# Moving the softmax scaling of the last prompt head's score blocks from the Scalar engine to GpSimd

A Trainium2 kernel in raw Bass, reviewed for correctness before it was run.

## The reference

~~~python
import jax
import jax.numpy as jnp
from jax import lax
import numpy as np
D_MODEL = 1024
BATCH = 1
SEQ = 512
DEPTH = 2
DEC_BATCH = 8
DEC_SEQ = 8
PAST_LEN = 512
PAGE_SIZE = 128
HEAD_DIM = 64
N_ATTN_HEADS = 8
D_ATTN = N_ATTN_HEADS * HEAD_DIM
D_CONV = D_MODEL - D_ATTN
D_MIX = D_ATTN + D_CONV
D_IN = 3 * D_ATTN + 2 * D_CONV
CONV_WIDTH = 31
CONV_HIST = CONV_WIDTH - 1
DIL_PAIRS = ((128, 1), (512, 4), (2048, 16))
WINDOW_MAX = max(w for w, _ in DIL_PAIRS)
QBLOCK = 128
ROT_DIM = HEAD_DIM // 4
ROPE_THETA = 500000.0
D_FF = -(-8 * D_MODEL // (3 * 256)) * 256
DN_ALPHA = (2 * DEPTH) ** 0.25
DN_BETA = (8 * DEPTH) ** -0.25
LN_EPS = 1e-5
NEG_INF = -1e30
kernel_name = 'hymba_dilated_conformer_decoder_step'
def _layernorm(x, g, b):
    xf = x.astype(jnp.float32)
    mu = jnp.mean(xf, axis=-1, keepdims=True)
    var = jnp.mean(jnp.square(xf - mu), axis=-1, keepdims=True)
    y = (xf - mu) * lax.rsqrt(var + LN_EPS)
    return (y * g.astype(jnp.float32) + b.astype(jnp.float32)).astype(x.dtype)
def _rmsnorm(x, g):
    xf = x.astype(jnp.float32)
    y = xf * lax.rsqrt(jnp.mean(jnp.square(xf), axis=-1, keepdims=True) + LN_EPS)
    return (y * g.astype(jnp.float32)).astype(x.dtype)
def _rope(x, pos):
    half = ROT_DIM // 2
    inv_freq = jnp.power(ROPE_THETA, -jnp.arange(half, dtype=jnp.float32) * 2.0 / ROT_DIM)
    ang = pos.astype(jnp.float32)[:, None] * inv_freq[None, :]
    cos = jnp.cos(ang)[None, :, None, :]
    sin = jnp.sin(ang)[None, :, None, :]
    xf = x.astype(jnp.float32)
    x1 = xf[..., :half]
    x2 = xf[..., half:ROT_DIM]
    out = jnp.concatenate([x1 * cos - x2 * sin, x2 * cos + x1 * sin, xf[..., ROT_DIM:]], axis=-1)
    return out.astype(x.dtype)
def _band_attention(q, k, v, w_sub):
    n, l, h, dh = q.shape
    nb = -(-l // QBLOCK)
    lp = nb * QBLOCK
    pad = lp - l
    qb = jnp.pad(q, ((0, 0), (0, pad), (0, 0), (0, 0))).reshape(n, nb, QBLOCK, h, dh)
    def key_blocks(t):
        tp = jnp.pad(t, ((0, 0), (QBLOCK, pad), (0, 0), (0, 0))).reshape(n, nb + 1, QBLOCK, h, dh)
        return jnp.concatenate([tp[:, :-1], tp[:, 1:]], axis=2)
    kb = key_blocks(k)
    vb = key_blocks(v)
    s = jnp.einsum('nbqhd,nbkhd->nbhqk', qb, kb, preferred_element_type=jnp.float32)
    blk = jnp.arange(nb)[:, None, None] * QBLOCK
    qpos = blk + jnp.arange(QBLOCK)[None, :, None]
    kpos = blk - QBLOCK + jnp.arange(2 * QBLOCK)[None, None, :]
    mask = (kpos >= 0) & (kpos <= qpos) & (kpos >= qpos - w_sub)
    s = jnp.where(mask[None, :, None], s, NEG_INF)
    lse = jax.nn.logsumexp(s, axis=-1)
    p = jnp.exp(s - lse[..., None])
    o = jnp.einsum('nbhqk,nbkhd->nbqhd', p.astype(vb.dtype), vb, preferred_element_type=jnp.float32)
    o = o.reshape(n, lp, h, dh)[:, :l]
    lse = lse.transpose(0, 1, 3, 2).reshape(n, lp, h)[:, :l]
    return o, lse
def _merge_dilations(outs, lses):
    wts = jax.nn.softmax(jnp.stack(lses, axis=0), axis=0)
    return jnp.sum(wts[..., None] * jnp.stack(outs, axis=0), axis=0)
def _by_residue(t, dil):
    b, s, h, dh = t.shape
    return t.reshape(b, s // dil, dil, h, dh).transpose(0, 2, 1, 3, 4).reshape(b * dil, s // dil, h, dh)
def _dilated_attention_prompt(q, k, v):
    b, s, h, dh = q.shape
    outs, lses = [], []
    for window, dil in DIL_PAIRS:
        l = s // dil
        o, lse = _band_attention(_by_residue(q, dil), _by_residue(k, dil), _by_residue(v, dil), window // dil)
        outs.append(o.reshape(b, dil, l, h, dh).transpose(0, 2, 1, 3, 4).reshape(b, s, h, dh))
        lses.append(lse.reshape(b, dil, l, h).transpose(0, 2, 1, 3).reshape(b, s, h))
    return _merge_dilations(outs, lses)
def _dilated_attention_sample(q, k_all, v_all):
    b, t, h, dh = q.shape
    buf = k_all.shape[1] - t
    outs, lses = [], []
    for window, dil in DIL_PAIRS:
        n_keys = window // dil + 1
        idx = buf + jnp.arange(t)[:, None] - dil * jnp.arange(n_keys)[None, :]
        valid = idx >= 0
        idx = jnp.maximum(idx, 0)
        kg = k_all[:, idx]
        vg = v_all[:, idx]
        s = jnp.einsum('bthd,btjhd->bthj', q, kg, preferred_element_type=jnp.float32)
        s = jnp.where(valid[None, :, None, :], s, NEG_INF)
        lse = jax.nn.logsumexp(s, axis=-1)
        p = jnp.exp(s - lse[..., None])
        outs.append(jnp.einsum('bthj,btjhd->bthd', p.astype(vg.dtype), vg, preferred_element_type=jnp.float32))
        lses.append(lse)
    return _merge_dilations(outs, lses)
def _dwconv_causal(u_hist, conv_w, conv_b):
    y = lax.conv_general_dilated(u_hist, conv_w[:, None, :], window_strides=(1,), padding='VALID',
                                 dimension_numbers=('NWC', 'WIO', 'NWC'), feature_group_count=D_CONV)
    return y + conv_b
def _mixer(h, pos, w_in, conv_w, conv_b, conv_ln_g, conv_ln_b, beta_attn, beta_conv, w_out, kv_past, conv_past):
    b, l, _ = h.shape
    z = h @ w_in
    q, k, v, g = jnp.split(z, [D_ATTN, 2 * D_ATTN, 3 * D_ATTN], axis=-1)
    q = _rope(q.reshape(b, l, N_ATTN_HEADS, HEAD_DIM), pos) * (HEAD_DIM ** -0.5)
    k = _rope(k.reshape(b, l, N_ATTN_HEADS, HEAD_DIM), pos)
    v = v.reshape(b, l, N_ATTN_HEADS, HEAD_DIM)
    if kv_past is None:
        o = _dilated_attention_prompt(q, k, v)
    else:
        k_all = jnp.concatenate([kv_past[0], k], axis=1)
        v_all = jnp.concatenate([kv_past[1], v], axis=1)
        o = _dilated_attention_sample(q, k_all, v_all)
    o = o.astype(h.dtype).reshape(b, l, D_ATTN)
    ga, gb = jnp.split(g, 2, axis=-1)
    u = ga * jax.nn.sigmoid(gb)
    if conv_past is None:
        u_hist = jnp.pad(u, ((0, 0), (CONV_HIST, 0), (0, 0)))
    else:
        u_hist = jnp.concatenate([conv_past, u], axis=1)
    cz = jax.nn.silu(_layernorm(_dwconv_causal(u_hist, conv_w, conv_b), conv_ln_g, conv_ln_b))
    merged = jnp.concatenate([_rmsnorm(o, beta_attn), _rmsnorm(cz, beta_conv)], axis=-1) @ w_out
    return merged, k, v, u_hist[:, -CONV_HIST:]
def _forward(x, c, pos, past_k, past_v, past_conv, params):
    (w_in, conv_w, conv_b, conv_ln_g, conv_ln_b, beta_attn, beta_conv, w_out,
     ln1_g, ln1_b, w_gate, w_up, w_down, ln2_g, ln2_b, w_ada, b_ada) = params
    new_k, new_v, new_conv = [], [], []
    for i in range(DEPTH):
        mod = jax.nn.silu(c) @ w_ada[i] + b_ada[i]
        sh1, sc1, g1, sh2, sc2, g2 = jnp.split(mod[:, None, :], 6, axis=-1)
        h = x * (1 + sc1) + sh1
        if past_k is None:
            kv_past, conv_past = None, None
        else:
            kv_past, conv_past = (past_k[i], past_v[i]), past_conv[i]
        mix, k, v, conv_state = _mixer(h, pos, w_in[i], conv_w[i], conv_b[i], conv_ln_g[i], conv_ln_b[i],
                                       beta_attn[i], beta_conv[i], w_out[i], kv_past, conv_past)
        x = _layernorm(DN_ALPHA * x + g1 * mix, ln1_g[i], ln1_b[i])
        h = x * (1 + sc2) + sh2
        f = (jax.nn.silu(h @ w_gate[i]) * (h @ w_up[i])) @ w_down[i]
        x = _layernorm(DN_ALPHA * x + g2 * f, ln2_g[i], ln2_b[i])
        if past_k is None:
            keep = min(WINDOW_MAX, x.shape[1])
            k = k[:, -keep:]
            v = v[:, -keep:]
        new_k.append(k)
        new_v.append(v)
        new_conv.append(conv_state)
    return x, jnp.stack(new_k), jnp.stack(new_v), jnp.stack(new_conv)
def setup_inputs(seed: int = 0) -> dict:
    key = jax.random.key(seed)
    ks = jax.random.split(key, 26)
    f32 = jnp.float32
    def nrm(k, shape, scale):
        return jax.random.normal(k, shape, f32) * scale
    buf = min(WINDOW_MAX, PAST_LEN)
    col_scale = jnp.ones((D_IN,), f32).at[2 * D_ATTN:3 * D_ATTN].set(DN_BETA)
    return {
        'x_prompt': nrm(ks[0], (BATCH, SEQ, D_MODEL), 1.0),
        'x_sample': nrm(ks[1], (DEC_BATCH, DEC_SEQ, D_MODEL), 1.0),
        'cache_k': nrm(ks[2], (DEPTH, DEC_BATCH, buf, N_ATTN_HEADS, HEAD_DIM), 1.0),
        'cache_v': nrm(ks[3], (DEPTH, DEC_BATCH, buf, N_ATTN_HEADS, HEAD_DIM), 1.0),
        'state_conv': nrm(ks[4], (DEPTH, DEC_BATCH, CONV_HIST, D_CONV), 0.5),
        'c_prompt': nrm(ks[5], (BATCH, D_MODEL), 1.0),
        'c_sample': nrm(ks[6], (DEC_BATCH, D_MODEL), 1.0),
        'w_in': nrm(ks[7], (DEPTH, D_MODEL, D_IN), D_MODEL ** -0.5) * col_scale,
        'conv_w': nrm(ks[8], (DEPTH, CONV_WIDTH, D_CONV), CONV_WIDTH ** -0.5),
        'conv_b': nrm(ks[9], (DEPTH, D_CONV), 0.02),
        'conv_ln_g': 1.0 + nrm(ks[10], (DEPTH, D_CONV), 0.05),
        'conv_ln_b': nrm(ks[11], (DEPTH, D_CONV), 0.02),
        'beta_attn': 1.0 + nrm(ks[12], (DEPTH, D_ATTN), 0.05),
        'beta_conv': 1.0 + nrm(ks[13], (DEPTH, D_CONV), 0.05),
        'w_out': nrm(ks[14], (DEPTH, D_MIX, D_MODEL), D_MIX ** -0.5 * DN_BETA),
        'ln1_g': 1.0 + nrm(ks[15], (DEPTH, D_MODEL), 0.05),
        'ln1_b': nrm(ks[16], (DEPTH, D_MODEL), 0.02),
        'w_gate': nrm(ks[17], (DEPTH, D_MODEL, D_FF), D_MODEL ** -0.5),
        'w_up': nrm(ks[18], (DEPTH, D_MODEL, D_FF), D_MODEL ** -0.5),
        'w_down': nrm(ks[19], (DEPTH, D_FF, D_MODEL), D_FF ** -0.5 * DN_BETA),
        'ln2_g': 1.0 + nrm(ks[20], (DEPTH, D_MODEL), 0.05),
        'ln2_b': nrm(ks[21], (DEPTH, D_MODEL), 0.02),
        'w_ada': nrm(ks[22], (DEPTH, D_MODEL, 6 * D_MODEL), 0.5 * D_MODEL ** -0.5),
        'b_ada': nrm(ks[23], (DEPTH, 6 * D_MODEL), 0.02),
    }
def reference(x_prompt, x_sample, cache_k, cache_v, state_conv, c_prompt, c_sample, w_in, conv_w, conv_b,
              conv_ln_g, conv_ln_b, beta_attn, beta_conv, w_out, ln1_g, ln1_b, w_gate, w_up, w_down,
              ln2_g, ln2_b, w_ada, b_ada):
    params = (w_in, conv_w, conv_b, conv_ln_g, conv_ln_b, beta_attn, beta_conv, w_out,
              ln1_g, ln1_b, w_gate, w_up, w_down, ln2_g, ln2_b, w_ada, b_ada)
    pos_prompt = jnp.arange(x_prompt.shape[1])
    pos_sample = PAST_LEN + jnp.arange(x_sample.shape[1])
    y_prompt, k_p, v_p, conv_p = _forward(x_prompt, c_prompt, pos_prompt, None, None, None, params)
    y_sample, k_s, v_s, conv_s = _forward(x_sample, c_sample, pos_sample, cache_k, cache_v, state_conv, params)
    return (y_prompt, y_sample, k_p, v_p, conv_p, k_s, v_s, conv_s)
_drawn_inputs = setup_inputs
def setup_inputs(seed=0):
    import zlib
    import numpy as np
    out = dict(_drawn_inputs(seed))
    spreads = {}
    factors = {'conv_b': 8.0, 'conv_ln_g': 8.0, 'conv_ln_b': 31.539, 'beta_attn': 8.0, 'beta_conv': 8.0}
    for name, (base, spread) in spreads.items():
        noise = np.random.default_rng([zlib.crc32(name.encode()), seed]).standard_normal(out[name].shape)
        drawn = base * np.exp(spread * noise) if base else spread * noise
        out[name] = jnp.asarray(drawn.astype(out[name].dtype))
    for name, factor in factors.items():
        out[name] = (out[name] * factor).astype(out[name].dtype)
    return out
~~~

## The kernel before

This version passed the check below.

Parts that the change does not touch are left out, as marked.

~~~python
from contextlib import ExitStack
import numpy as np
import concourse.bass as bass
from concourse import mybir
F32 = mybir.dt.float32
F32R = mybir.dt.float32r
ACT = mybir.ActivationFunctionType
ALU = mybir.AluOpType
P = 128
D = 1024
DEPTH = 2
SEQ = 512
NB, NT = 8, 8
NS = NB * NT
T = SEQ + NS
H = T // 2
HP_ = SEQ - H
KT = D // P
HD = 64
NH = 8
DA = NH * HD
CT = DA // P
FF = 2816
FT = FF // P
CW = 31
HIST = CW - 1
PAST = 512
NVEC = CT * CW + 5 * CT + 4 * KT
EPS = 1e-5
ALPHA = (2 * DEPTH) ** 0.25
SCALE = HD ** -0.5
NEG = -1e30
LAG = 2
HF = 3
MOST = 3.0e38
M_ORDER = [*range(4, 8), *range(4)]
QB = SEQ // P
UNIT = KT * P
NR, NW = 2, 3
N_IN, N_OUT, N_GU = 2 * CT + 3 * CT, KT, 2 * FT
DN_K = (8, 8, 6)
N_DN = KT * len(DN_K)
# ... lines 43 to 45 left out
UL = DN0 + N_DN
QKV0 = 2 * CT
Z_IN = 0
Z_OUT = Z_IN + N_IN // 2
Z_GU = Z_OUT + N_OUT // 2
Z_DN = Z_GU + N_GU // 2
ZL = Z_DN + KT // 2
NC_ = NB + 1
GW = 32
NG = P // GW
SECTIONS = 6 * DEPTH
QUAD = NG * 512
QUADS = 4 * SECTIONS
FIRST = 8
SH1, SC1, G1, SH2, SC2, G2 = range(6)
MOD_AT = [None, None, 0, 1, 2, 3, 4, 5, 0, 1, 2, 6]
ADA_BANK = (7, 7, 5, 7, 5, 7)
IN_QUADS = {8: 2, 9: 3, 10: 4, 11: 5, 12: 6, 13: 7, 14: 8, 15: 9}
OUT_QUADS = {16: (22, 3), 17: (22, 7), 18: (23, 3), 19: (23, 7), 20: (24, 3), 21: (24, 7), 22: (25, 3), 23: (25, 7)}
GU_QUAD0 = 24
DN_QUAD0 = GU_QUAD0 + FT
V_CW = 0
V_CB = V_CW + CT * CW
V_CG = V_CB + CT
V_CLB = V_CG + CT
V_BA = V_CLB + CT
V_BC = V_BA + CT
V_G1 = V_BC + CT
V_B1 = V_G1 + KT
V_G2 = V_B1 + KT
V_B2 = V_G2 + KT
E_OFF = [P * (q * (q + 1) // 2) for q in range(QB)]
E_ALL = P * QB * (QB + 1) // 2
PT_OFF = [0]
for _k in range(QB - 1):
    PT_OFF.append(PT_OFF[-1] + (QB - _k) * P)
SWAP = [i + 8 if i < 8 else i - 8 if i < 16 else i for i in range(32)]
KM = 5
CENTRED = ((0, 3), (3, 5), (5, 6), (6, 7), (7, 8))
NCEN = len(CENTRED)
TW, TG = 96, 6
PER = dict(h_f=2 * KT, hs_f=2 * KT, h_hi=2 * KT, h_lo=2 * KT, x_hat=2 * KT, ln_done=2 * KT,
           rope_done=2 * CT, vt_ps=2 * CT, vnat_ready=2 * CT, q_zero=1, qz_ready=2 * CT,
           s_ps=2 * QB * CT, s_free=2 * QB * CT, exp_ready=2 * QB * CT, rden_ready=CT, es_ready=2 * QB * CT,
           pt_ps=2 * QB * CT, pt_ready=2 * QB * CT, o_ps=CT, o_free=CT,
           ss_ps=CT, nms_ready=CT, exps_ready=CT, rdens_ready=CT, pts_ps=CT, pts_ready=2 * CT, os_ps=CT, os_ready=CT,
           ost_ps=CT, o_done=2 * CT, hist=16, hist_zero=1,
           conv_done=CT, c_sum=1, c_mean=1, c_cent=CT, c_sq=CT, c_rows=1, c_rows_sb=1, c_var=1, c_sd=1, c_rcol=1, c_spread=1,
           c_norm=CT, cz=CT, z_sq=CT, z_rows=1, z_rows_sb=1, p_sq=1, t_sq=1, o_rows=1, o_rows_sb=1, m_var=1, m_sd=1, m_rcol=1,
           m_spread=2, rstdc_sb=1, m_f=CT, m_hi=2 * CT, m_lo=2 * CT,
           ln_sum=4, ln_mean=2, ln_cent=2 * NCEN, ln_acc=2, ln_sq=2 * NCEN, ln_rows=2, ln_rows_sb=2, ln_rest=2,
           ln_cols=2, ln_var=2, ln_sd=2, ln_rcol=2, ln_rstd=4, a_hi=FT, a_lo=FT, vec_used=1)
class Steps:
    def __init__(self, eng, sem):
        self.eng, self.sem, self.n = eng, sem, 0
    def of(self, ins):
        ins.then_inc(self.sem, 1)
        self.n += 1
        return self.n
    def wait(self, n):
        if n:
            self.eng.wait_ge(self.sem, n)
    def link(self, ins):
        self.wait(self.of(ins))
    def restart(self):
        if self.n:
            self.wait(self.n)
            self.eng.sem_clear(self.sem)
            self.n = 0
def need(eng, sem, n):
    if n > 0:
        eng.wait_ge(sem, n)
def trunk(nc, xT, cT, ba_d, w_ada, w_mix, w_dn, kc_d, vc_d, st_d, vec_d, rope_d, eye_d, mp_d, msc_d, msn_d,
          y_d, k_d, v_d, cp_d, cs_d):
    with ExitStack() as ctx:
        def sb(name, shape, dt=F32, where=ctx):
            return where.enter_context(nc.sbuf_tensor("sb_" + name, shape, dt))
        s = {}
        for name in list(PER) + ["first_consts", "consts", "c_ready", "c_zero", "vec_in", "ada_used", "ada_sb",
                                 "ada_t", "ada_out", "mod_ready", "hi_ready", "lo_ready", "w_used", "dve_steps", "pool_steps",
                                 "k_st", "v_st", "cv_st", "y_st"]:
            s[name] = ctx.enter_context(nc.semaphore(name))
        w_in = [ctx.enter_context(nc.semaphore(f"w_in{j}")) for j in range(NR)]
        z_free = [ctx.enter_context(nc.semaphore(f"z_free{j}")) for j in range(2)]
        x_in = [ctx.enter_context(nc.semaphore(f"x_in{j}")) for j in range(2)]
        big_in = [ctx.enter_context(nc.semaphore(f"big_in{j}")) for j in range(FIRST)]
        r_in = [ctx.enter_context(nc.semaphore(f"r_in{j}")) for j in range(2)]
        ca_in = [ctx.enter_context(nc.semaphore(f"ca_in{j}")) for j in range(2)]
        cb_in = [ctx.enter_context(nc.semaphore(f"cb_in{j}")) for j in range(2)]
# ... lines 135 to 156 left out
        eps = small[:, 85:86]
        nm8, den8, rden8 = ([small[:, 16 * k + 8 * j:16 * k + 8 * j + 8] for j in range(2)] for k in range(3))
        mxs = [small[:, 64 + 2 * p:66 + 2 * p] for p in range(CT)]
        dens, rdens = ([small[:, 72 + 4 * k + p:73 + 4 * k + p] for p in range(CT)] for k in range(2))
# ... lines 161 to 174 left out
        with ExitStack() as a:
# ... lines 176 to 199 left out
            E = sb("E", [P, 2, E_ALL], where=a)
# ... lines 201 to 203 left out
            PT = sb("PT", [P, 2, E_ALL], where=a)
# ... lines 205 to 223 left out
        SQ, MEAN, ACC = (sq_x, sq_h), (mean_x, mean_h), (acc_x, acc_h)
        ps = ctx.enter_context(nc.psum_tensor("ps", [P, 8, 512], F32))
        sel = eye[:].rearrange("p (g c) -> p g c", g=NG)[:, :, 0:NC_]
        Z = [ps[:, 0:2, 0:H], ps[:, 2:4, 0:H]]
        C_SUM, C_STAT, O_STAT = ps[:, 2:4, 0:H], ps[:, 6:8, 0:H], ps[:, 4:6, 0:H]
        C_COLS, M_COLS = ps[0:TW, 6, H + 32:H + 32 + TG], ps[0:TW, 4, H + 32:H + 32 + 2 * TG]
        MEAN_PS, REST_PS = ps[:, 6:8, 512 - H:512], ps[:, 6:8, 0:H]
        ROWS_PS = RSTD_PS = ps[:, 4:6, 0:H]
        COLS_PS = ps[0:TW, 5, H + 32:H + 32 + 2 * TG]
# ... lines 233 to 259 left out
        QK_BANKS = [(4, 5)] * CT
        TS_BANKS = [(4, 7), (2, 3), (2, 3), (2, 3)]
        PV_BANK = [4, 0, 0, 0]
        OT_AT = [(4, 2 * P), (1, 0), (1, 0), (1, 0)]
        VT_BANKS = [(6, 5), (6, 5), (6, 5), (0, 1)]
# ... lines 265 to 365 left out
        def x_ready(eng, l, q, kt):
            if l == q == 0:
                eng.wait_ge(s["mod_ready"], 1)
                eng.wait_ge(x_in[kt // (KT // 2)], 16)
            else:
                eng.wait_ge(s["x_hat"], (2 * l + q - 1) * KT + kt + 1)
        @block.gpsimd
        def _(pool):
            st = Steps(pool, s["pool_steps"])
            def modulate(l, q):
                for kt in range(KT):
                    hs, xs = by_seq(hf[:, kt % HF, SEQ:T]), by_seq(x[:, kt, SEQ:T])
                    x_ready(pool, l, q, kt)
                    need(pool, s["h_lo"], (2 * l + q) * KT + kt + 1 - HF)
                    st.link(nc.gpsimd.tensor_tensor(hs, xs, h_mul[:, kt, 1:].unsqueeze(2).to_broadcast([P, NB, NT]), ALU.mult))
                    nc.gpsimd.tensor_tensor(hs, hs, h_add[:, kt, 1:].unsqueeze(2).to_broadcast([P, NB, NT]), ALU.add)\
                        .then_inc(s["hs_f"], 1)
                st.restart()
            def spread_queries(l, p):
                pool.wait_ge(s["rope_done"], nth(l, "rope_done", 2 * p))
                pool.wait_ge(s["q_zero"], l + 1)
                for e in range(2):
                    own = Qz[e * HD:(e + 1) * HD, p, 0, e * NT:]
                    own = bass.AP(own.tensor, own.offset, [list(own.ap[0]), [2 * GW, NB // 2], [GW + 2 * NT, 2], [1, NT]])
                    nc.gpsimd.tensor_copy(own, qk[e * HD:(e + 1) * HD, p, SEQ:T].rearrange("p (g b t) -> p g b t", g=NB // 2, b=2))\
                        .then_inc(s["qz_ready"], 1)
            for l in range(DEPTH):
                modulate(l, 0)
                pool.wait_ge(s["w_used"], l * UL + 1)
                nc.gpsimd.memset(uP[:, :, 0:HIST], 0.0).then_inc(s["hist_zero"], 1)
                nc.gpsimd.memset(Qz[:], 0.0).then_inc(s["q_zero"], 1)
                for p in range(CT):
                    spread_queries(l, p)
                for q, z0 in enumerate((Z_OUT, Z_DN)):
                    for m in range(1, KM):
                        pool.wait_ge(z_free[m % 2], z_taken(l, z0, m // 2))
                        st.wait(st.n)
                        st.of(nc.gpsimd.tensor_tensor(ACC[q][:], (x[:, 0] if m == 1 else ACC[q][:]), x[:, m], ALU.add))
                    st.restart()
                    pool.sem_inc(s["ln_acc"], 1)
                    if q == 0:
                        modulate(l, 1)
        @block.scalar
        def _(act):
            def split(l, u):
                g = l * UL + u
                if g >= DEPTH * UL:
                    return
                act.wait_ge(w_in[g % NR], 16 * (g // NR + 1))
                need(act, s["w_used"], g - NW + 1)
                nc.scalar.activation(w_hi[:, g % NW, :], w_raw[:, g % NR, :], ACT.Copy).then_inc(s["hi_ready"], 1)
            def computed(l, u):
                act.wait_ge(s["w_used"], l * UL + u + 1)
            def modulate(l, q):
                def scaled(kt):
                    x_ready(act, l, q, kt)
                    need(act, s["h_lo"], (2 * l + q) * KT + kt + 1 - HF)
                    nc.scalar.activation(hf[:, kt % HF, 0:SEQ], x[:, kt, 0:SEQ], ACT.Identity, scale=h_mul[:, kt, 0:1],
                                         bias=h_add[:, kt, 0:1]).then_inc(s["h_f"], 1)
                def high(k):
                    act.wait_ge(s["h_f"], nth(l, "h_f", q * KT + k))
                    act.wait_ge(s["hs_f"], nth(l, "hs_f", q * KT + k))
                    nc.scalar.activation(h_hi[:, k, :], hf[:, k % HF, :], ACT.Copy).then_inc(s["h_hi"], 1)
                for kt in range(2):
                    scaled(kt)
                    high(kt)
                scaled(2)
# ... lines 433 to 461 left out
            def exps(l, p):
                for i in range(2 * QB):
                    q, e = divmod(i, 2)
                    c = q * 2 + e
                    act.wait_ge(s["s_free"], nth(l, "s_free", p * 2 * QB + i))
                    blk = E[:, e, E_OFF[q]:E_OFF[q] + (q + 1) * P]
                    nc.scalar.activation(blk, blk, ACT.Exp, bias=nm8[p % 2][:, c:c + 1], scale=-1.0,
                                         accum_out=den8[p % 2][:, c:c + 1]).then_inc(s["exp_ready"], 1)
            def shares(l, p, e):
                act.wait_ge(s["rden_ready"], nth(l, "rden_ready", p))
                for q in range(QB):
                    c = q * 2 + e
                    blk = E[:, e, E_OFF[q]:E_OFF[q] + (q + 1) * P]
                    nc.scalar.activation(blk, blk, ACT.Copy, scale=rden8[p % 2][:, c:c + 1]).then_inc(s["es_ready"], 1)
            def turned(l, p, j0, j1):
                need(act, s["o_ps"], l * CT + p)
# ... lines 478 to 522 left out
            for l in range(DEPTH):
# ... lines 524 to 530 left out
                for w in range(1, N_IN):
# ... lines 532 to 553 left out
                    p, j = divmod(w - QKV0 - 3, 3)
                    if p < 0:
                        continue
                    if j == 0:
                        exps(l, p)
                    elif j == 1:
                        values_by_token(l, p)
                        if p:
                            outputs(l, p - 1)
                        for e in range(2):
                            shares(l, p, e)
                        if p == 1:
                            sample_turned(l, 0)
                        if p == 2:
                            sample_own(l, 0)
                    else:
                        if p == 0:
                            turned(l, p, 0, 8)
                            sample_exps(l, 0)
                        elif p == 1:
                            turned(l, p, 0, 4)
                            sample_outputs(l, 0)
                            turned(l, p, 4, 8)
                        else:
                            turned(l, p, 0, 8)
                            sample_exps(l, 1)
                computed(l, N_IN - 1)
                nc.scalar.activation(halves(vT[:, CT - 1]), Z[1], ACT.Copy).then_inc(z_free[1], 1)
                exps(l, 3)
                values_by_token(l, 3)
                shares(l, 3, 0)
                outputs(l, 2)
                sample_turned(l, 1)
                shares(l, 3, 1)
                turned(l, 3, 0, 4)
                sample_exps(l, 2)
                sample_outputs(l, 1)
                split(l, N_IN + 2)
                turned(l, 3, 4, 8)
                sample_own(l, 1)
                act.wait_ge(s["cv_st"], 32 * (l + 1))
                act.wait_ge(s["c_sum"], l + 1)
                nc.scalar.activation(halves(meanc[:]), C_SUM, ACT.Copy, scale=1.0 / DA).then_inc(s["c_mean"], 1)
                outputs(l, 3)
                for c in range(CT):
                    act.wait_ge(s["c_cent"], nth(l, "c_cent", c))
                    nc.scalar.activation(sqc[:, c], y[:, c], ACT.Square).then_inc(s["c_sq"], 1)
                    if c == 1:
                        sample_turned(l, 2)
                act.wait_ge(s["c_rows"], l + 1)
                nc.scalar.activation(halves(rowsc[:]), C_STAT, ACT.Copy).then_inc(s["c_rows_sb"], 1)
                sample_exps(l, 3)
                nc.scalar.preload_act_table(ACT.Sqrt)
                sample_outputs(l, 2)
                act.wait_ge(s["c_var"], l + 1)
                nc.scalar.activation(c_sd_col, C_COLS, ACT.Sqrt, scale=1.0 / (GW * DA), bias=eps[0:TW]).then_inc(s["c_sd"], 1)
                nc.scalar.preload_act_table(ACT.Silu)
                sample_own(l, 2)
                sample_turned(l, 3)
                act.wait_ge(s["o_free"], nth(l, "o_free", CT - 1))
                nc.scalar.activation(sqm[:, :, 0:SEQ], oT[:, :, 0:SEQ], ACT.Square).then_inc(s["p_sq"], 1)
                for c in range(CT):
                    act.wait_ge(s["c_norm"], nth(l, "c_norm", c))
                    nc.scalar.activation(y[:, c], y[:, c], ACT.Silu, scale=vec[:, V_CG + c:V_CG + c + 1],
                                         bias=vec[:, V_CLB + c:V_CLB + c + 1]).then_inc(s["cz"], 1)
                    if c == 1:
                        sample_own(l, 3)
# ... lines 621 to 691 left out
        def _(dve):
# ... lines 693 to 704 left out
            def affine(g, b, sc, sh):
                g, b = g.unsqueeze(2).to_broadcast([P, KT, NC_]), b.unsqueeze(2).to_broadcast([P, KT, NC_])
                st.of(nc.vector.tensor_tensor(h_mul[:], sc, g, ALU.mult))
                st.link(nc.vector.tensor_tensor(h_add[:], sc, b, ALU.mult))
                st.link(nc.vector.tensor_tensor(h_add[:], h_add[:], sh, ALU.add))
            def modulate(l, q, ahead, scale=None):
                for kt in range(-2, KT + 1):
                    if kt > 0:
# ... lines 713 to 720 left out
            def conv_tap(c):
# ... lines 722 to 726 left out
                if w == 0:
                    ins = nc.vector.tensor_scalar(yp, up, tap, vec[:, V_CB + c:V_CB + c + 1], ALU.mult, ALU.add)
                else:
                    ins = nc.vector.scalar_tensor_tensor(out=yp, in0=up, scalar=tap, in1=yp, op0=ALU.mult, op1=ALU.add)
                if w < CW - 1:
                    tap_step[c] = st.of(ins)
# ... lines 733 to 740 left out
            def conv_sample(l, c):
                done = []
                tap = vec[:, V_CW + c * CW:V_CW + (c + 1) * CW].unsqueeze(1).unsqueeze(1).to_broadcast([P, NB // 2, NT, CW])
                for j in range(2):
                    win = uS[:, c, j * NB // 2:(j + 1) * NB // 2, :]
                    win = bass.AP(win.tensor, win.offset, [list(win.ap[0]), [HIST + NT, NB // 2], [1, NT], [1, CW]])
                    st.wait(sample_step[j])
                    done.append(st.of(nc.vector.tensor_tensor(taps[:, j], win, tap, ALU.mult)))
                for j in range(2):
                    part = y[:, c, SEQ + j * NS // 2:SEQ + (j + 1) * NS // 2].rearrange("p (b t) -> p b t", b=NB // 2)
# ... lines 751 to 753 left out
                ys = y[:, c, SEQ:T]
                sample_step[1] = st.of(nc.vector.tensor_scalar(ys, ys, vec[:, V_CB + c:V_CB + c + 1], None, ALU.add))
            def prompt_halves(u, m):
                return ((Z[u][:, 0], slice(0, H)), (Z[u][:, 1, 0:HP_], slice(H, SEQ)))
            def sample_part(u):
                return Z[u][:, 1, HP_:H].rearrange("p (b t) -> p b t", b=NB)
            def mix_residual(m, g):
                u, dst = m % 2, gm[:, m % 2]
                hs = by_seq(dst[:, SEQ:T])
                st.of(nc.vector.tensor_tensor(hs, sample_part(u), by_seq(rstdc[:, SEQ:T]), ALU.mult))
                for z, part in prompt_halves(u, m):
                    st.of(nc.vector.scalar_tensor_tensor(out=dst[:, part], in0=z, scalar=g[:, m, 0:1], in1=rstdc[:, part],
                                                         op0=ALU.mult, op1=ALU.mult))
                st.wait(st.n - 2)
                st.link(nc.vector.tensor_tensor(hs, hs, g[:, m, 1:].unsqueeze(2).to_broadcast([P, NB, NT]), ALU.mult))
                if m > KM:
                    dve.wait_ge(s["ln_cent"], nth(l, "ln_cent", m - 3))
                nc.vector.tensor_tensor(x[:, m, :], x[:, m, :], dst, ALU.add).then_inc(z_free[u], 1)
            def ffn_residual(m, g):
                u, hs = m % 2, by_seq(gate[:, 0:NS])
                st.wait(st.n)
                if m > KM:
                    dve.wait_ge(s["ln_cent"], nth(l, "ln_cent", NCEN + m - 3))
                st.of(nc.vector.tensor_tensor(hs, sample_part(u), g[:, m, 1:].unsqueeze(2).to_broadcast([P, NB, NT]), ALU.mult))
                for z, part in prompt_halves(u, m):
                    st.of(nc.vector.scalar_tensor_tensor(out=x[:, m, part], in0=z, scalar=g[:, m, 0:1], in1=x[:, m, part],
                                                         op0=ALU.mult, op1=ALU.add))
                st.wait(st.n - 2)
                xs = by_seq(x[:, m, SEQ:T])
# ... lines 783 to 794 left out
            def take_rest(l, q, k):
                xk = halves(x[:, k, :])
                st.of(nc.vector.scalar_tensor_tensor(out=xk, in0=REST_PS, scalar=-1.0 / D, in1=xk, op0=ALU.mult, op1=ALU.add))
            def norm_last(l, q):
                for j in range(2):
# ... lines 800 to 810 left out
            def normalise(l, q, k):
# ... lines 812 to 817 left out
                if k == 0:
                    dve.wait_ge(s["ln_rstd"], nth(l, "ln_rstd", 2 * q))
                    st.of(nc.vector.tensor_tensor(xk[:, 0], xk[:, 0], RSTD_PS[:, 0], ALU.mult))
                    dve.wait_ge(s["ln_rstd"], nth(l, "ln_rstd", 2 * q + 1))
                    ins = nc.vector.tensor_tensor(xk[:, 1], xk[:, 1], RSTD_PS[:, 1], ALU.mult)
                    st.wait(st.n)
                else:
                    ins = nc.vector.tensor_tensor(xk, xk, RSTD_PS, ALU.mult)
                ins.then_inc(s["x_hat"], 1)
            def ada_bias(sec):
# ... lines 828 to 836 left out
            def rotate(l, p, j):
# ... lines 838 to 840 left out
                st.of(nc.vector.stream_shuffle(zswap[:], zraw[:, j, :], SWAP))
                st.of(nc.vector.tensor_tensor(zcos[:], zraw[:, j, :], rope[:, 0, :], ALU.mult))
                st.wait(st.n - 1)
                st.link(nc.vector.tensor_tensor(zswap[:], zswap[:], rope[:, 1, :], ALU.mult))
                nc.vector.tensor_tensor(qk[:, j * CT + p, :], zcos[:], zswap[:], ALU.add).then_inc(s["rope_done"], 1)
            def maxima(l, p, between=(0, 0, 0, 0)):
                for q in range(QB):
                    w = (q + 1) * P
                    for e in range(2):
                        i = 2 * q + e
                        if q == e == 0:
                            need(dve, s["pt_ps"], (l * CT + p) * 2 * QB)
                        dve.wait_ge(s["s_ps"], nth(l, "s_ps", p * 2 * QB + i))
                        nc.vector.tensor_tensor_reduce(E[:, e, E_OFF[q]:E_OFF[q] + w], ps[:, 4 + i % 3, 0:w], mp[:, SEQ - w:SEQ],
                                                       -SCALE, MOST, ALU.add, ALU.min, nm8[p % 2][:, i:i + 1]).then_inc(s["s_free"], 1)
                    conv_taps(between[q], CT)
            def denominators(l, p):
                dve.wait_ge(s["exp_ready"], nth(l, "exp_ready", (p + 1) * 2 * QB - 1))
                nc.vector.reciprocal(rden8[p % 2], den8[p % 2]).then_inc(s["rden_ready"], 1)
            def sample_maxima(l, p):
                b0, b1 = QK_BANKS[p]
# ... lines 862 to 886 left out
            for l in range(DEPTH):
# ... lines 888 to 897 left out
                for w in range(1, N_IN):
                    if w % 2 == 0 and w <= QKV0:
# ... lines 900 to 905 left out
                        dve.wait_ge(z_free[0], z_taken(l, Z_IN, i))
                        st.of(nc.vector.tensor_tensor(uP[:, i, HIST:HIST + H], Z[1][:, 0], sg[:, 0:H], ALU.mult))
                        tap_step[i] = st.of(nc.vector.tensor_tensor(uP[:, i, HIST + H:HIST + SEQ], Z[1][:, 1, 0:HP_], sg[:, H:SEQ],
                                                                    ALU.mult))
                        nc.vector.tensor_tensor(uS[:, i, :, HIST:HIST + NT], by_seq(Z[1][:, 1, HP_:H]), by_seq(sg[:, SEQ:T]),
                                                ALU.mult).then_inc(z_free[1], 1)
                    if w > QKV0 and (w - 1 - QKV0) % 3 < 2:
                        rotate(l, *divmod(w - 1 - QKV0, 3))
# ... lines 914 to 953 left out
                for c in range(CT):
                    nc.vector.tensor_tensor(halves(y[:, c, :]), halves(y[:, c, :]), C_STAT, ALU.mult).then_inc(s["c_norm"], 1)
                for c in range(CT):
                    k = M_ORDER[c]
                    dve.wait_ge(s["m_hi"], nth(l, "m_hi", c))
                    nc.vector.scalar_tensor_tensor(out=h_lo[:, k, :], in0=y[:, c], scalar=vec[:, V_BC + c:V_BC + c + 1],
                                                   in1=h_hi[:, k, :].bitcast(F32), op0=ALU.mult, op1=ALU.subtract)\
                        .then_inc(s["m_lo"], 1)
                    nc.vector.tensor_tensor(sqc[:, c], y[:, c], y[:, c], ALU.mult).then_inc(s["z_sq"], 1)
                dve.wait_ge(s["m_sd"], l + 1)
                st.link(nc.vector.reciprocal(m_rstd_col, m_sd_col))
                nc.vector.tensor_tensor(ratio_col, m_rstd_col[:, TG:2 * TG], m_sd_col[:, 0:TG], ALU.mult).then_inc(s["m_rcol"], 1)
                dve.wait_ge(s["m_spread"], 2 * l + 1)
                for c in range(CT + 1):
                    if c < CT:
                        if c >= 2:
                            dve.wait_ge(s["m_lo"], nth(l, "m_lo", CT + c - 2))
                        nc.vector.scalar_tensor_tensor(out=halves(mt[:, c % 2, :]), in0=halves(oT[:, c, :]),
                                                       scalar=vec[:, V_BA + c:V_BA + c + 1], in1=O_STAT,
                                                       op0=ALU.mult, op1=ALU.mult).then_inc(s["m_f"], 1)
                    if c:
                        k = M_ORDER[CT + c - 1]
# ... lines 976 to 995 left out
                for j, v0 in enumerate((V_G1, V_B1)):
                    st.link(nc.vector.tensor_scalar(pend[:, j], vec[:, v0:v0 + KT], ALPHA, None, ALU.mult))
                norm_last(l, 0)
                modulate(l, 1, [lambda: split(l, OUT0 + KT + 2)], lambda k: normalise(l, 0, k))
                st.restart()
                for i in range(FT):
# ... lines 1002 to 1008 left out
                    need(dve, s["a_lo"], l * FT + i)
                    nc.vector.tensor_tensor(halves(af[:]), Z[1], halves(gate[:]), ALU.mult).then_inc(z_free[1], 1)
                    dve.wait_ge(s["a_hi"], l * FT + i + 1)
                    nc.vector.tensor_tensor(a_lo[:, i], af[:], a_hi[:, i].bitcast(F32), ALU.subtract).then_inc(s["a_lo"], 1)
# ... lines 1013 to 1015 left out
                for m in range(KT):
                    for r in range(3):
# ... lines 1018 to 1021 left out
                        if r == 2:
# ... lines 1023 to 1026 left out
                            if m == KT - 1:
# ... lines 1028 to 1030 left out
                                for j, v0 in enumerate((V_G2, V_B2)):
                                    st.of(nc.vector.tensor_scalar(pend[:, j], vec[:, v0:v0 + KT], ALPHA if l < DEPTH - 1 else 1.0,
                                                                  None, ALU.mult))
                                st.wait(st.n)
                                dve.sem_inc(s["vec_used"], 1)
# ... lines 1036 to 1041 left out
        def _(pe):
            def product(l, u, hi, lo, k0, nk, z, first=True, last=True, hook=None):
                g = l * UL + u
                pe.wait_ge(s["lo_ready"], g + 1)
# ... lines 1046 to 1143 left out
                ins.then_inc(s["ada_used"], 1)
            def ada_turn(k):
                pe.wait_ge(s["ada_sb"], k + 1)
                dst = ps[:, ADA_BANK[k], 0:2 * KT * NC_].rearrange("p (g q c) -> p q g c", g=NG, q=4)
                for q in range(4):
                    ins = nc.tensor.matmul(dst[:, q], ada_o[:, q * P:(q + 1) * P], sel,
                                           start=True, stop=True)
                ins.then_inc(s["ada_t"], 1)
            def score_piece(l, p, i):
                q, e = divmod(i, 2)
                f, bank, w = slice(e * HD, (e + 1) * HD), 4 + i % 3, (q + 1) * P
                n = l * CT + p
                if i == 0:
                    pe.wait_ge(s["rope_done"], nth(l, "rope_done", 2 * p + 1))
                    need(pe, s["s_free"], n * 2 * QB)
                    need(pe, s["vnat_ready"], 2 * n)
                    if p == 1:
                        pe.wait_ge(s["nms_ready"], nth(l, "nms_ready", 0))
                    if p == 2:
                        pe.wait_ge(s["os_ready"], nth(l, "os_ready", 0))
                    if p == 3:
                        pe.wait_ge(s["nms_ready"], nth(l, "nms_ready", 1))
                        pe.wait_ge(s["o_done"], nth(l, "o_done", 1))
                if i == 2:
                    need(pe, s["pt_ready"], n * 2 * QB)
                if i >= 3:
                    pe.wait_ge(s["s_free"], n * 2 * QB + i - 2)
                nc.tensor.matmul(ps[:, bank, 0:w], qk[f, p, q * P:(q + 1) * P], qk[f, CT + p, 0:w], start=True, stop=True)\
                    .then_inc(s["s_ps"], 1)
            def turn_piece(l, p, j):
                e, k = divmod(j, QB)
                n = (l * CT + p) * 2 * QB
                if k == 0:
                    pe.wait_ge(s["es_ready"], n + QB * (e + 1))
                if j == 0:
                    pe.wait_ge(s["s_free"], n + 2 * QB)
                    if p < 3:
                        pe.wait_ge(s["vnat_ready"], nth(l, "vnat_ready", 2 * p))
                if j == 1:
                    if l == 0 and p == 0:
                        pe.wait_ge(s["ada_out"], SH2 + 1)
                    need(pe, s["o_free"], l * CT + p)
                    if p == 1:
                        pe.wait_ge(s["pts_ready"], nth(l, "pts_ready", 1))
                if j >= 2:
                    pe.wait_ge(s["pt_ready"], n + j - 1)
                for q in range(k, QB):
                    o = E_OFF[q] + k * P
                    ins = nc.tensor.transpose(ps[:, 6 + j % 2, (q - k) * P:(q - k + 1) * P], E[:, e, o:o + P], eye[:])
                ins.then_inc(s["pt_ps"], 1)
            def output_step(l, p, k):
                n = (l * CT + p) * 2 * QB
                if k == 0:
                    pe.wait_ge(s["vnat_ready"], nth(l, "vnat_ready", 2 * p))
                    pe.wait_ge(s["pt_ready"], n + 2 * QB)
                for e in range(2):
                    f = slice(e * HD, (e + 1) * HD)
                    ins = nc.tensor.matmul(ps[f, 7, k * P:SEQ], vnat[:, k, p * P + e * HD:p * P + (e + 1) * HD],
                                           PT[:, e, PT_OFF[k]:PT_OFF[k] + (QB - k) * P], start=k == 0, stop=k == QB - 1)
                if k == QB - 1:
                    ins.then_inc(s["o_ps"], 1)
            def turn_values(l, p, part):
                u = QKV0 + 3 * p + 2
                bank, n = VT_BANKS[p][part], l * CT + p
                pe.wait_ge(z_free[u % 2], z_taken(l, Z_IN, u // 2))
                if p < 3:
                    pe.wait_ge(s["s_free"], (n + 1) * 2 * QB)
                else:
                    pe.wait_ge(z_free[0], z_taken(l, Z_IN, N_IN // 2 - 1))
# ... lines 1213 to 1218 left out
            def sample_scores(l, p):
# ... lines 1220 to 1223 left out
                for sem in sems:
                    pe.wait_ge(sem, value)
                pe.wait_ge(s["qz_ready"], nth(l, "qz_ready", 2 * p + 1))
                pe.wait_ge(s["s_free"], (l * CT + (1, 3, 4, 4)[p]) * 2 * QB)
                if p < 2:
                    pe.wait_ge(s["vnat_ready"], nth(l, "vnat_ready", (1, 5)[p]))
                if p == 1:
                    pe.wait_ge(s["o_done"], nth(l, "o_done", 1))
                if p == 3:
                    pe.wait_ge(s["nms_ready"], nth(l, "nms_ready", 2))
                for src, bank, cols in ((None, b0, PAST), (qk[:, CT + p, SEQ:T], b1, NS)):
                    for b2 in range(2):
                        for g in range(NG):
                            b = 2 * g + b2
                            ins = nc.tensor.matmul(ps[g * GW:(g + 1) * GW, bank, 0:cols], Qz[:, p, b, :],
                                                   keys[:, b, :] if src is None else src, start=b2 == 0, stop=b2 == 1)
                ins.then_inc(s["ss_ps"], 1)
            def sample_turn(l, p):
# ... lines 1242 to 1245 left out
                if p == 0:
                    pe.wait_ge(s["s_free"], (l * CT + 2) * 2 * QB)
                    pe.wait_ge(s["o_free"], nth(l, "o_free", 0))
                else:
# ... lines 1250 to 1274 left out
            def sample_back(l, p):
                bank, o = OT_AT[p]
                pe.wait_ge(s["os_ready"], nth(l, "os_ready", p))
                if p == 0:
                    pe.wait_ge(s["s_free"], (l * CT + 3) * 2 * QB)
                if p == 1:
                    pe.wait_ge(s["vnat_ready"], nth(l, "vnat_ready", 7))
# ... lines 1282 to 1324 left out
            for l in range(DEPTH):
# ... lines 1326 to 1444 left out
                for i in range(1, FT):
                    for j in range(2):
                        pe.wait_ge(z_free[j], z_taken(l, Z_GU, i - 1))
                        product(l, GU0 + 2 * i + j, h_hi, h_lo, 0, KT, Z[j], hook=gate_up(i) if j else None)
                for m in range(KT):
                    j = m % 2
# ... lines 1451 to 1472 left out
TAPS = [[0, 0, 0, 5, 5, 5, 5, 5, 3, 5, 4, 0, 6, 7, 0, 8, 12, 0, 7, 7],
        [0, 0, 0, 5, 5, 5, 5, 3, 2, 2, 0, 0, 6, 7, 0, 8, 12, 0, 7, 7]]
TAPS_S = [2, 2, 2, 3]
TAPS_TAIL = [2, 6, 6]
def kernel(**v):
# ... lines 1478 to 1502 left out
    pos = np.concatenate([np.arange(SEQ), np.tile(PAST + np.arange(NT), NB)]).astype(f)
    half = HD // 8
    inv = np.power(f(500000.0), -np.arange(half, dtype=f) * f(2.0) / f(2 * half)).astype(f)
    ang = (pos[None, :] * inv[:, None]).astype(f).astype(np.float64)
    cos, sin = np.ones((P, T)), np.zeros((P, T))
    for h0 in (0, HD):
# ... lines 1509 to 1511 left out
    def masks(diff, bound4=PAST):
        ok = diff >= 0
        n = (ok & (diff <= 128)).astype(f) + (ok & (diff % 4 == 0) & (diff <= bound4)) + (ok & (diff % 16 == 0))
        return np.where(n > 0, np.log(np.maximum(n, 1)) / SCALE, NEG).astype(f)
    i = np.arange(P)[:, None]
    mp = masks(np.concatenate([d * P + i - np.arange(P)[None] for d in range(QB - 1, -1, -1)], axis=1))
    t = i % NT
    msc = masks(PAST + t - np.arange(PAST)[None])
    key = np.arange(NS)[None]
    msn = masks(np.where(key // NT == i // (2 * NT), t - key % NT, -1))
    x_all = np.concatenate([v["x_prompt"][0], v["x_sample"].reshape(NS, D)], axis=0)
# ... lines 1523 to 1534 left out
    for name, a in ins.items():
        arrays[name] = np.ascontiguousarray(a)
        args[name] = nc.dram_tensor(name, a.shape, F32, kind="ExternalInput").ap()
    for name, shape in outs.items():
        args[name] = nc.dram_tensor(name, shape, F32, kind="ExternalOutput").ap()
# ... lines 1540 to 1547 left out
    cs = r["cs_d"].transpose(0, 3, 4, 2, 1).reshape(DEPTH, NB, HIST, DA)
    return (yy[None, :SEQ], yy[SEQ:].reshape(NB, NT, D),
            kk[:, None, :SEQ].reshape(DEPTH, 1, SEQ, *heads), vv[:, None, :SEQ].reshape(DEPTH, 1, SEQ, *heads), cp,
            kk[:, SEQ:].reshape(DEPTH, NB, NT, *heads), vv[:, SEQ:].reshape(DEPTH, NB, NT, *heads), cs)
~~~

## The change

The tail of the attention phase loads the Scalar engine heavily, while GpSimd is idle between spreading the sample queries and summing the layer-norm accumulators. The change gives GpSimd the four multiplications by the reciprocal denominator for the second head of the last head pair. They signal on a new semaphore, `es_pool`. The tensor engine's transposes for that head wait on it, and `es_ready` is recounted at 28 increments per layer.

~~~diff
--- before.py
+++ after.py
@@ -85,9 +85,9 @@
 NCEN = len(CENTRED)
 TW, TG = 96, 6
 PER = dict(h_f=2 * KT, hs_f=2 * KT, h_hi=2 * KT, h_lo=2 * KT, x_hat=2 * KT, ln_done=2 * KT,
            rope_done=2 * CT, vt_ps=2 * CT, vnat_ready=2 * CT, q_zero=1, qz_ready=2 * CT,
-           s_ps=2 * QB * CT, s_free=2 * QB * CT, exp_ready=2 * QB * CT, rden_ready=CT, es_ready=2 * QB * CT,
+           s_ps=2 * QB * CT, s_free=2 * QB * CT, exp_ready=2 * QB * CT, rden_ready=CT, es_ready=2 * QB * CT - QB, es_pool=QB,
            pt_ps=2 * QB * CT, pt_ready=2 * QB * CT, o_ps=CT, o_free=CT,
            ss_ps=CT, nms_ready=CT, exps_ready=CT, rdens_ready=CT, pts_ps=CT, pts_ready=2 * CT, os_ps=CT, os_ready=CT,
            ost_ps=CT, o_done=2 * CT, hist=16, hist_zero=1,
            conv_done=CT, c_sum=1, c_mean=1, c_cent=CT, c_sq=CT, c_rows=1, c_rows_sb=1, c_var=1, c_sd=1, c_rcol=1, c_spread=1,
@@ -395,8 +395,13 @@
                 nc.gpsimd.memset(uP[:, :, 0:HIST], 0.0).then_inc(s["hist_zero"], 1)
                 nc.gpsimd.memset(Qz[:], 0.0).then_inc(s["q_zero"], 1)
                 for p in range(CT):
                     spread_queries(l, p)
+                pool.wait_ge(s["qz_ready"], nth(l, "qz_ready", 2 * CT - 1))
+                pool.wait_ge(s["rden_ready"], nth(l, "rden_ready", 3))
+                for q in range(QB):
+                    blk = E[:, 1, E_OFF[q]:E_OFF[q] + (q + 1) * P]
+                    nc.gpsimd.tensor_scalar(blk, blk, rden8[1][:, 2 * q + 1:2 * q + 2], None, ALU.mult).then_inc(s["es_pool"], 1)
                 for q, z0 in enumerate((Z_OUT, Z_DN)):
                     for m in range(1, KM):
                         pool.wait_ge(z_free[m % 2], z_taken(l, z0, m // 2))
                         st.wait(st.n)
@@ -583,9 +588,8 @@
                 values_by_token(l, 3)
                 shares(l, 3, 0)
                 outputs(l, 2)
                 sample_turned(l, 1)
-                shares(l, 3, 1)
                 turned(l, 3, 0, 4)
                 sample_exps(l, 2)
                 sample_outputs(l, 1)
                 split(l, N_IN + 2)
@@ -1173,9 +1177,12 @@
             def turn_piece(l, p, j):
                 e, k = divmod(j, QB)
                 n = (l * CT + p) * 2 * QB
                 if k == 0:
-                    pe.wait_ge(s["es_ready"], n + QB * (e + 1))
+                    if (p, e) == (3, 1):
+                        pe.wait_ge(s["es_pool"], nth(l, "es_pool", QB - 1))
+                    else:
+                        pe.wait_ge(s["es_ready"], nth(l, "es_ready", (2 * p + e + 1) * QB - 1))
                 if j == 0:
                     pe.wait_ge(s["s_free"], n + 2 * QB)
                     if p < 3:
                         pe.wait_ge(s["vnat_ready"], nth(l, "vnat_ready", 2 * p))
~~~

## The check

The check is the build for the chip, then a run in the instruction-level simulator with its race detector on. The run must end, and the outputs must be finite and agree with the reference within bounds. The ways it can end:

A. it passes
B. a data race: two accesses to the same memory (SBUF, PSUM or DRAM) that nothing orders, a PSUM bank conflict among them
C. a semaphore race: a wait that different increments can meet, or an increment or clear that is not ordered with a wait and can change what the wait sees
D. deadlock or hang: instructions wait on each other for ever, whether the build finds the cycle, the simulator stops, or the run times out
E. NaN or inf turns up in an output or on the way
F. wrong values: finite, but they differ from the reference by more than the check allows
G. a read of memory that was never written or still holds another tile's data, or an access out of bounds
H. the build refuses the kernel: no space, an operand or instruction that the hardware rules do not allow, or a check of the builder such as low-precision accumulation
I. the chip stops the program with an error

## The review, before the run

**Counts of `es_ready`.** The Scalar engine still calls `shares` for pairs 0 to 2 with both heads (24 increments) and `shares(l, 3, 0)` (4). That makes 28, equal to `2 * QB * CT - QB`. The new wait `nth(l, "es_ready", (2 * p + e + 1) * QB - 1)` comes to 28l + 4(2p+e+1). Pair 0 waits for 4 and 8, and pair 3 with e=0 waits for 28. In layer 1 the waits run from 32 to 56, and the total incremented is 56. The old base `n + QB * (e + 1)` assumed 32 per layer, and it is gone from `turn_piece`.

**Counts of `es_pool`.** There are four increments per layer. The wait is 4l+4, so it needs all four blocks. Only GpSimd increments this semaphore.

**GpSimd reading `E` and `rden8`.** Each vector maximum writes its `E` block and raises `s_free`. The Scalar `exps` waits for that and raises `exp_ready`. `denominators` waits for all eight exps of the pair before `rden_ready`. GpSimd waits for `nth(l, "rden_ready", 3)`, so exponentials and reciprocals are both finished. For p=3 the slot is `rden8[1]`, and column `2 * q + 1` is the old `c = q * 2 + e` with e=1.

**Concurrent accesses.** `shares(l, 3, 0)` and the e=0 transposes touch `E[:, 0]`, while GpSimd touches `E[:, 1]`. The four GpSimd blocks are disjoint. Each in-place operation reads the partitions it writes, so the Trainium skill's GPSIMD page, which warns that consecutive Pool instructions do not order the eight cores, gives no hazard here.

**Reuse afterwards.** Transposes 4 to 7 read `E[:, 1]` after `es_pool`. The next layer's `maxima` begins with `need(dve, s["pt_ps"], (l * CT + p) * 2 * QB)`, which is 32 at layer 1. This orders the new `E` write, and through the same chain the GpSimd read of `rden8[1]`, before either buffer is rewritten.

**Ordering the old wait gave for free.** Waiting on the Scalar `shares(l, 3, 1)` also told the tensor engine that `outputs(l, 2)` and `sample_turned(l, 1)` were done. `turn_piece` at j=1 waits on `o_free`, covering the first. At j≥2 it waits on `pt_ready` from `turned(l, 3, ...)`, which follows both in Scalar program order. At j=4 it needs `n + 3`, beyond the old position of the removed call, so no such ordering is lost.

**Deadlock.** GpSimd reaches the new code after `spread_queries(l, 3)`. Its `qz_ready` wait is 8l+8, met by its own increments. `rden_ready` depends on the scores, exponentials and vector work, none of which needs later GpSimd work. Its next task, the accumulators, waits on `z_free` in the output projection, after these transposes. Of the transposes, `turned(l, 3, 0, 4)` needs only the e=0 ones. No cycle appears.

**Operands and numerics.** `tensor_scalar(blk, blk, scalar, None, ALU.mult)` follows the vector form already used, with a [128, 1] fp32 scalar. All operands are in SBUF, so the rule against GpSimd touching PSUM is respected. Copy with a scale is the same fp32 product. The blocks were already written, and their widths are unchanged.

**Semaphore supply.** Those visible rise to about 116. The skill overview gives 256 per core, though any reserved number is not shown.

**Least trusted place.** This is the recount of `es_ready`: an omitted line still counting 32 per layer could hang. The visible producer and consumer agree, and no other use appears. The builder's acceptance of the GpSimd operation with a pointer scalar comes second.

Chances: A 90%, B 3%, C 1%, D 2%, E 0.5%, F 1%, G 0.5%, H 1.5%, I 0.5%.

Forecast: A

## The result

The version passed the check.

## An earlier try

An earlier version of this change failed with a data race:

~~~text
RaceCondition: Serialization hazard (Pool instruction with Q7 core 0 reading SBUF partitions 64-79 then Pool instruction with Q7 core 4 reading SBUF partitions 64-79): the earlier instruction is Pool instruction #31 and engine Pool is only synchronized with Pool instructions through #27 when the current instruction issues; two Q7 cores both reading, or both writing, the same 16 SBUF partitions at the same time can corrupt data and hang the Pool engine (seen on trn2 hardware). Make the Pool engine wait for the earlier instruction's completion before it issues the current one.
Earlier instruction:
I-683 :  PL TensorCopy out=[dt.float32@sb_Qz_set+66312:[[1024, 64], [64, 4], [48, 2], [1, 8]]] in=[dt.float32@sb_qk_set+297152:[[4608, 64], [1, 64]]]  update:S[qz_ready]++1
Current instruction:
[cut]
~~~

From that version to this one:

~~~diff
--- before.py
+++ after.py
@@ -390,18 +390,19 @@
                     nc.gpsimd.tensor_copy(own, qk[e * HD:(e + 1) * HD, p, SEQ:T].rearrange("p (g b t) -> p g b t", g=NB // 2, b=2))\
                         .then_inc(s["qz_ready"], 1)
             for l in range(DEPTH):
                 modulate(l, 0)
                 pool.wait_ge(s["w_used"], l * UL + 1)
                 nc.gpsimd.memset(uP[:, :, 0:HIST], 0.0).then_inc(s["hist_zero"], 1)
                 nc.gpsimd.memset(Qz[:], 0.0).then_inc(s["q_zero"], 1)
                 for p in range(CT):
                     spread_queries(l, p)
+                pool.wait_ge(s["qz_ready"], nth(l, "qz_ready", 2 * CT - 1))
                 pool.wait_ge(s["rden_ready"], nth(l, "rden_ready", 3))
                 for q in range(QB):
                     blk = E[:, 1, E_OFF[q]:E_OFF[q] + (q + 1) * P]
                     nc.gpsimd.tensor_scalar(blk, blk, rden8[1][:, 2 * q + 1:2 * q + 2], None, ALU.mult).then_inc(s["es_pool"], 1)
                 for q, z0 in enumerate((Z_OUT, Z_DN)):
                     for m in range(1, KM):
                         pool.wait_ge(z_free[m % 2], z_taken(l, z0, m // 2))
                         st.wait(st.n)
                         st.of(nc.gpsimd.tensor_tensor(ACC[q][:], (x[:, 0] if m == 1 else ACC[q][:]), x[:, m], ALU.add))
~~~

## Which parts matter

Each of these was run through the same check:

- the change without its part at lines 399 to 399 (from `for q, z0 in enumerate((Z_OUT, Z_DN)):`) of the kernel before: deadlocked ("DeadlockException: Deadlock detected! / simulate(): machine quiescent with 16 timeline(s) still parked — deadlock: /   core 0 I-1274: parked on SemWait { wait: SyncWait { sync_type: semaphore, id: 117, ant_name: Some("pt_ps"), wait_mode: sem_ge_imm, wait_value: Some(29), wait_reg: None }, receive_overhead_ns: 8 }")
- the change without its part at lines 1177 to 1177 (from `pe.wait_ge(s["es_ready"], n + QB * (e + 1))`) of the kernel before: deadlocked ("DeadlockException: Deadlock detected! / simulate(): machine quiescent with 16 timeline(s) still parked — deadlock: /   core 0 I-1286: parked on SemWait { wait: SyncWait { sync_type: semaphore, id: 117, ant_name: Some("pt_ps"), wait_mode: sem_ge_imm, wait_value: Some(29), wait_reg: None }, receive_overhead_ns: 8 }")

## Why

The version passed. Three places carried most of the risk.

**GpSimd against its own earlier copies.** `spread_queries` ends with a copy for e=1 that works on partitions 64 to 127. The new `tensor_scalar` works on all 128 partitions. The earlier try's message has Q7 core 0 reading partitions 64-79 for the first kind of instruction, and core 4 reading the same partitions for the second. So, by this message, a core's share counts from the partition where the instruction starts.

The named `TensorCopy` writes at offset 66312 with a step of 1024 per partition. That is 64 × 1024 + 776, and 776 = 3 × 256 + 8, so it is p=3, e=1, the last copy of a layer. The message does not name the layer, but #31 is too low a Pool count for layer 1, so it points to layer 0.

The earlier try had only `pool.wait_ge(s["rden_ready"], nth(l, "rden_ready", 3))` between copies and products. That wait follows the scores, exponentials and reciprocals of pair 3, and nothing visible in that chain waits on pair 3's `qz_ready`.

The repair is `pool.wait_ge(s["qz_ready"], nth(l, "qz_ready", 2 * CT - 1))`. It waits for 8l+8, the completion of all eight copies of every layer so far. A count one lower would leave out the very copy the message names (not run). The second instruction is cut from the message. That it was the first `tensor_scalar` is inferred from code order, from core 4, and from the repair.

Before the change, the next GpSimd instructions after the copies were the accumulator sums. They wait on `z_free` in the output projection, far behind the sample scores that wait on `qz_ready`. The later position gave that order; the new, earlier position does not.

**The handover through `es_pool`.** Four increments per layer meet a wait for 4l+4. With the GpSimd block left out, nothing increments `es_pool`. The tensor engine's `turn_piece(l, 3, 4)` then waits for ever, and a wait for `pt_ps` ≥ 29 stays parked. In layer 0 that number fits: 24 transposes' increments from pairs 0 to 2, four from j=0 to 3, and the 29th from j=4.

**The recount of `es_ready`.** The Scalar engine now gives 28 per layer. With the old wait kept, p=3, e=1 of layer 0 asks for 24 + 8 = 32. In Scalar code order, `turned(l, 3, 4, 8)` comes before the `shares` of layer 1, which would give the next increments. The tensor engine at j=4 waits for those increments. The parked wait for `pt_ps` ≥ 29 fits the Scalar engine standing in `turned`, whose body is left out. The run deadlocked.

**Data in `E`.** Exponentials precede `rden_ready`, which precedes GpSimd, then `es_pool`, then transposes. The next layer's `need(dve, s["pt_ps"], (l * CT + p) * 2 * QB)` waits for 32 before `E` is rewritten. Keeping `shares(l, 3, 1)` beside the new products was not run. By the code, both engines would write the same blocks with nothing ordering them.

The evidence does not settle whether the move saves time.

## On a chip

The pass leaves open what the four products cost on a chip: the Trainium skill's SBUF page says GpSimd shares a port pair with VectorE, and a VectorE instruction with two SBUF inputs contends with a GpSimd instruction that reads SBUF. No timing is shown. The tool message says that two cores reading the same partitions was seen to corrupt data and hang on hardware; the added wait removes the pair it reported, but no chip run is shown.

## The review in hindsight

The forecast was right, and the recount was sound: 28 increments against waits that end at 28l + 28, with four `es_pool` increments against 4l+4. Both runs with a part left out confirm that these had to match.

There is one real flaw. The review closed the GpSimd-to-GpSimd question with "Each in-place operation reads the partitions it writes" and looked only at the four products among themselves. It did not set them against the copies just before, `qk[e * HD:(e + 1) * HD, p, SEQ:T]`, which start at partition 64 for e=1.

The line that makes this safe, `pool.wait_ge(s["qz_ready"], nth(l, "qz_ready", 2 * CT - 1))`, was examined only for deadlock ("met by its own increments"). A wait by an engine on increments carried by its own compute instructions holds what that engine does next until those instructions are complete, and that should have prompted the question of what it protects. By the same reasoning, a version without this line would have been judged free of that hazard, and the earlier try shows that such a version fails.

## What to carry to other kernels

When work is moved onto GpSimd, compare each new instruction with the Pool instructions before and after it by start partition and partition count. If two ranges that both instructions read, or both write, overlap and start differently, two cores can touch the same 16 partitions, and the later instruction must be ordered behind the earlier one's completion, even when both only read. When an increment is taken from a semaphore, recount every wait on it, for each layer: the old count hung at the last wait of layer 0. Treat an engine's wait on its own semaphore as a guard, and find what it guards before passing over it.
